# A change to a kernel

A Trainium2 kernel in Tile. Each change is traced through the code before it is run; then its result is given, and at the end why.

## The inputs

From the reference program:

~~~python
D_MODEL = 1024
BATCH = 1
SEQ = 256
DEPTH = 2
EPS = 1e-6
HEAD_DIM = 64
ATTN_PATTERNS = ((128, 1), (512, 4), (2048, 16))
N_ATTN_GROUPS = 3
HEADS_PER_GROUP = 8
N_ATTN_HEADS = N_ATTN_GROUPS * HEADS_PER_GROUP
ATTN_WIDTH = N_ATTN_HEADS * HEAD_DIM
ATTN_OUT_WIDTH = HEADS_PER_GROUP * HEAD_DIM
ROPE_THETA = 10000.0
SSD_WIDTH = 2 * D_MODEL
SSD_HEAD_DIM = 64
SSD_HEADS = SSD_WIDTH // SSD_HEAD_DIM
SSD_GROUPS = 8
SSD_HEADS_PER_GROUP = SSD_HEADS // SSD_GROUPS
SSD_STATE = 128
SSD_CHUNK = 128
SSD_CONV = 4
SSD_XBC_WIDTH = SSD_WIDTH + 2 * SSD_GROUPS * SSD_STATE
LRU_BLOCKS = 16
LRU_BLOCK_WIDTH = 80
LRU_WIDTH = LRU_BLOCKS * LRU_BLOCK_WIDTH
LRU_CONV = 4
LRU_C = 8.0
N_BRANCHES = 3
IN_SPLITS = (ATTN_WIDTH, ATTN_WIDTH, ATTN_WIDTH, SSD_WIDTH, SSD_XBC_WIDTH, SSD_HEADS,
             LRU_WIDTH, LRU_WIDTH, N_BRANCHES * D_MODEL)
IN_COLS = sum(IN_SPLITS)
MOE_GROUPS = 4
EXPERTS_PER_GROUP = 8
N_EXPERTS = MOE_GROUPS * EXPERTS_PER_GROUP
TOP_K = 2
~~~

## The kernel

This version passes the check below. Parts that the changes do not touch are left out, as marked.

~~~python
import math
from collections import deque
from contextlib import ExitStack, nullcontext
import numpy as np
import concourse.bass as bass
import concourse.tile as tile
from concourse import mybir
F32 = mybir.dt.float32
F32R = mybir.dt.float32r
I32 = mybir.dt.int32
AF = mybir.ActivationFunctionType
OP = mybir.AluOpType
AX = mybir.AxisListType
DEPTH = 2
EPS = 1e-6
NEG = -1e30
CAP = 64
SSD_EVERY = 4
N_PAGES, N_HALF = 41, 10
DENSE, BRANCH, OUT, MOE, MOE_END = (4, 8), (99, 9), (99, 3), (99, 4), (99, 18)
Q0, K0, V0, Z0, X0, DT0, LG0, LX0, MG0 = 0, 1536, 3072, 4608, 6656, 10752, 10784, 12064, 13344
def _chunks():
    ch = []
    def put(kind, i, c0, n=512):
        ch.append((kind, i, [(c0, c0 + n)]))
    b0, c0 = X0 + 2048, X0 + 3072
    for s in range(2):
        put("B", s, b0 + 512 * s)
        put("C", s, c0 + 512 * s)
        put("X", 2 * s, X0 + 1024 * s)
        put("X", 2 * s + 1, X0 + 1024 * s + 512)
    for g in range(3):
        put("v", g, V0 + 512 * g)
    for hp in range(4):
        for kind, base in (("q", Q0), ("k", K0)):
            ch.append((kind, hp, [(base + (8 * g + 2 * hp + j) * 64 + 32 * e, base + (8 * g + 2 * hp + j) * 64 + 32 * e + 32)
                                  for e in range(2) for g in range(3) for j in range(2)]))
    for i in range(4):
        put("z", i, Z0 + 512 * i)
    for n in range(2):
        put("m", (n, 1), MG0 + 1024 + 512 * n)
    put("lx", 0, LX0)
    put("lx", 1, LX0 + 512)
    ch.append(("lxg", 0, [(LX0 + 1024, LX0 + 1280), (LG0, LG0 + 256)]))
    put("lg", 0, LG0 + 256)
    put("lg", 1, LG0 + 768)
    for b in (0, 2):
        for n in range(2):
            put("m", (n, b), MG0 + 1024 * b + 512 * n)
    return ch
CHUNKS = _chunks()
CHUNK_W = [sum(hi - lo for lo, hi in pieces) for _, _, pieces in CHUNKS]
CHUNK_AT = [1024 * sum(CHUNK_W[:i]) for i in range(len(CHUNKS) + 1)]
def _straddles(i):
    return 0 < i < 10 and (128 * i) % 80 != 0
LRU_B = [0]
for _i in range(10):
    LRU_B.append(LRU_B[-1] + (4 if _straddles(_i) else 2))
_COLS = {}
_nc = 0
# ... lines 61 to 64 left out
NCOL = _nc
MODC = _COLS["cw"][0]
_CONST = {}
def _consts():
    i = np.arange(128)
    parts = []
    def put(name, a):
        off = sum(p.shape[1] for p in parts)
        _CONST[name] = (off, off + a.shape[1])
        parts.append(np.ascontiguousarray(a, dtype=np.float32))
    le = (i[:, None] <= i[None, :]).astype(np.float32)
    put("ident", np.eye(128))
    put("le", le)
    put("ones", np.ones((128, 1)))
    put("gt", 1.0 - le)
    put("sel", i[:, None] % 32 == 0)
    put("fold", i[:, None] % 32 == np.arange(32)[None, :])
    put("freq", np.broadcast_to((np.float32(10000.0) ** (-np.arange(32, dtype=np.float32) / np.float32(32)))[None],
# ... lines 83 to 92 left out
CONSTS = _consts()
EARLY = _CONST["mask"][0]
def bc(ap, shape):
    return ap.to_broadcast(shape)
class Pages:
    def __init__(self, pool, n):
        self.pool, self.n, self.live, self.on_free = pool, n, 0, None
        self.peak = 0
    def get(self, shape, dtype, name):
        assert self.live < self.n, name
        self.live += 1
        self.peak = max(self.peak, self.live)
        return self.pool.tile(shape, dtype, name=name, tag="page")
    def free(self, n=1):
        self.live -= n
        if self.on_free:
            self.on_free()
class Ring:
    def __init__(self, nc, pages, loads):
        self.nc, self.pages, self.loads = nc, pages, deque(loads)
        self.ready = deque()
        self.reserve = 0
        self.ahead = 8
        pages.on_free = self.pump
        self.on = False
    def start(self):
        self.on = True
        self.pump()
    def pump(self):
        while self.on and self.loads and len(self.ready) < self.ahead and self.pages.live < self.pages.n - self.reserve:
            self.issue()
    def issue(self):
        shape, src = self.loads.popleft()
        t = self.pages.get(shape, F32, "w")
        self.last = self.nc.sync.dma_start(t, src).ins
        self.ready.append(t)
    def take(self):
        if not self.ready:
            self.issue()
        t = self.ready.popleft()
        self.pump()
        return t
class Side:
    def __init__(self):
        self.clock, self.threads = 0, []
    def add(self, gen):
        self.threads.append([self.clock, gen])
    def tick(self, most=3):
        self.clock += 1
        n = 0
        for t in list(self.threads):
            if n >= most:
                break
            if t[0] <= self.clock:
                n += 1
                try:
                    t[0] = self.clock + next(t[1])
                except StopIteration:
                    self.threads.remove(t)
    def drain(self, keep=0):
        while len(self.threads) > keep:
            self.tick(99)
def trunk(tc, a, out, dbg=None):
    nc = tc.nc
    ctx = ExitStack()
    with ctx:
        cpool = ctx.enter_context(tc.tile_pool(name="const", bufs=1))
        small = ctx.enter_context(tc.tile_pool(name="small", bufs=1))
        ppool = ctx.enter_context(tc.tile_pool(name="pages", bufs=N_PAGES))
        psum = ctx.enter_context(tc.tile_pool(name="ps", bufs=1, space=bass.MemoryType.PSUM))
        Trunk(tc, nc, a, out, cpool, small, ppool, psum, dbg).run()
class Trunk:
    def __init__(self, tc, nc, a, out, cpool, small, ppool, psum, dbg):
        self.tc, self.nc, self.a, self.out = tc, nc, a, out
        self.cpool, self.small, self.psum = cpool, small, psum
        self.dbg = dbg
        self.pages = Pages(ppool, N_PAGES)
        self.side = Side()
        self.nmain = 0
        self.nsplit = 0
        self.on_pool = False
        self.table_op = None
    def dump(self, name, ap):
        if self.dbg and name in self.dbg:
            self.nc.gpsimd.dma_start(self.dbg[name], ap)
    def const(self, name):
        lo, hi = _CONST[name]
        return self.cn[:, lo:hi]
    def col(self, l, name):
        lo, hi = _COLS[name]
        if lo < MODC:
            return self.modc[:, l, lo:hi]
        assert l == self.cols_of
        return self.cols[:, lo - MODC:hi - MODC]
    def k(self, shape, name, bufs=2, dtype=F32):
        return self.small.tile(shape, dtype, name=name, tag=name, bufs=bufs)
    def half(self, shape, name, dtype=F32):
        return self.small.tile(shape, dtype, name=name, tag="half", bufs=N_HALF)
    def warm(self, f, after):
        t = self.k([128, 1], "warm", 1)
        self.act(t, after, f, scale=0.0)
    def pm(self):
        t = self.psum.tile([128, 512], F32, name="pm", tag="pm", bufs=4)
        return t
    def ps(self):
        t = self.psum.tile([128, 512], F32, name="pside", tag="pside", bufs=4)
        return t
    def after(self, ins):
        return self.tc.issue_after(ins) if ins else nullcontext()
    def mm(self, o, l, r, start=True, stop=True):
        return self.nc.tensor.matmul(o, l, r, start=start, stop=stop, skip_group_check=True)
    def mm3(self, o, lh, ll, rh, rl, start, stop):
        self.mm(o, lh, rh, start, False)
        self.mm(o, lh, rl, False, False)
        self.mm(o, ll, rh, False, stop)
    def tr(self, o, i):
        self.nc.tensor.transpose(o, i, self.ident)
    def act(self, o, i, f, chain=False, **kw):
        if not chain and f in (AF.Copy, AF.Identity, AF.Square):
            self.nc.scalar.activation(out=o, in_=i, func=f, **kw)
            return
        with self.after(self.table_op):
            self.table_op = self.nc.scalar.activation(out=o, in_=i, func=f, **kw).ins
    def copy(self, o, i):
        self.nc.scalar.activation(out=o, in_=i, func=AF.Copy)
    def tt(self, o, x, y, op):
        self.nc.vector.tensor_tensor(out=o, in0=x, in1=y, op=op)
    def ts(self, o, x, s1, op0, s2=None, op1=None):
        if op1 is None:
            self.nc.vector.tensor_scalar(o, x, s1, None, op0=op0)
        else:
            self.nc.vector.tensor_scalar(o, x, s1, s2, op0=op0, op1=op1)
    def stt(self, o, x, s, y, op0, op1):
        self.nc.vector.scalar_tensor_tensor(out=o, in0=x, scalar=s, in1=y, op0=op0, op1=op1)
    def rmax(self, o, x):
        self.nc.vector.tensor_reduce(out=o, in_=x, axis=AX.X, op=OP.max)
    def rsum(self, o, x):
        self.nc.vector.tensor_reduce(out=o, in_=x, axis=AX.X, op=OP.add)
    def split_act(self, hi, lo, src, n=None):
        self.copy(hi, src)
        self.tt(lo, src, hi.bitcast(F32), OP.subtract)
    def run(self):
        nc, a = self.nc, self.a
        self.cn = self.cpool.tile([128, CONSTS.shape[1]], F32, name="cn")
        self.modc = self.cpool.tile([128, DEPTH, MODC], F32, name="modc")
        self.x = [self.pages.get([128, 1024], F32, f"x{b}") for b in range(2)]
        cT = self.cpool.tile([128, 8], F32, name="cT")
        pos = self.cpool.tile([128, 2], I32, name="pos")
        nc.scalar.dma_start(cT, a["c"])
        for b in range(2):
            nc.scalar.dma_start(self.x[b], a["x"][b * 128:(b + 1) * 128])
        nc.scalar.dma_start(self.modc, a["modc"])
        nc.scalar.dma_start(self.cn[:, 0:EARLY], a["consts"][:, 0:EARLY])
        nc.gpsimd.dma_start(pos, a["positions"])
        self.load_cols(0)
        self.ident = self.const("ident")
        self.eps = self.cpool.tile([128, 1], F32, name="eps")
        nc.vector.memset(self.eps, EPS)
        self.ler = self.cpool.tile([128, 128], F32R, name="ler")
        self.oner = self.cpool.tile([128, 1], F32R, name="oner")
        self.gtr = self.cpool.tile([128, 128], F32R, name="gtr")
        self.acol = [self.cpool.tile([128, 32], F32, name=f"acol{l}") for l in range(DEPTH)]
        ca = self.k([128, 8], "ca", 1)
        self.act(ca, cT, AF.Silu)
        self.c32 = self.cpool.tile([128, 8, 32], F32, name="c32")
        nc.vector.tensor_copy(self.c32, bc(ca[:, :, None], [128, 8, 32]))
        self.filler = {}
        jobs = self.jobs = [self.layer_jobs(l) for l in range(DEPTH)]
        loads = []
        for l in range(DEPTH):
            for phase in jobs[l]:
                loads += [j.loads[q] for j, q in phase if q is not None]
            for j in self.filler[l]:
                loads += j.loads
            loads += self.expert_loads(l)
        self.ring = Ring(nc, self.pages, loads)
        self.dense_claim()
        self.ring.reserve, self.ring.ahead = 6, 99
        self.ring.start()
        with self.after(self.ring.last):
            nc.sync.dma_start(self.cn[:, EARLY:], a["consts"][:, EARLY:])
        self.pos_in = pos
        for l in range(DEPTH):
            self.layer(l, jobs[l])
        self.final()
    def load_cols(self, l):
        self.cols = self.k([128, NCOL - MODC], "cols", 1)
        self.rows = self.k([128, 100], "rows", 1)
        self.nc.gpsimd.dma_start(self.cols, self.a["cols"][l])
        self.nc.gpsimd.dma_start(self.rows, self.a["rows"][l])
        self.cols_of = l
    def rope_tables(self, pos):
        nc = self.nc
        pf = self.k([128, 2], "pf", 1)
        nc.vector.tensor_copy(pf, pos)
        self.cos = self.cpool.tile([128, 2, 32], F32, name="cos")
        self.sin = self.cpool.tile([128, 2, 32], F32, name="sin")
        self.nsin = self.cpool.tile([128, 2, 32], F32, name="nsin")
        ang = self.k([128, 2, 32], "ang", 1)
        kk = self.k([128, 2, 32], "angk", 1)
        for b in range(2):
            self.ts(ang[:, b], self.const("freq"), pf[:, b:b + 1], OP.mult)
        big = 12582912.0
        self.ts(kk, ang, 1.0 / (2 * math.pi), OP.mult, big, OP.add)
        self.ts(kk, kk, big, OP.subtract)
        c1 = 6.28125
        c2 = 0.0019350051879882812
        c3 = 2 * math.pi - c1 - c2
        for c in (c1, c2, c3):
            self.stt(ang, kk, -c, ang, OP.mult, OP.add)
        self.ts(ang, ang, math.pi - 1e-6, OP.min, -(math.pi - 1e-6), OP.max)
        self.act(self.sin, ang, AF.Sin)
        self.stt(kk, ang, -1.0, ang, OP.mult, OP.max)
        self.ts(kk, kk, -1.0, OP.mult, math.pi / 2, OP.add)
        self.act(self.cos, kk, AF.Sin)
        self.ts(self.nsin, self.sin, -1.0, OP.mult)
    def ada_job(self, l, n, kind, i):
        return Job(self, "ada", [([128, 2, 512], self.a["ada_w"][l, n, q]) for q in range(4)], (l, n, kind, i))
    def gate_page(self, l, i):
        g = self.gate[l, i] = self.pages.get([128, 1024], F32, "gate")
        src = self.a["ada_b"][l:l + 1, (2 + 3 * i) * 1024:(3 + 3 * i) * 1024]
        self.nc.gpsimd.dma_start(g, bass.AP(tensor=src.tensor, offset=src.offset, ap=[[0, 128], [1, 1024]]))
    def ada_finish(self, job):
        l, n, kind, i = job.arg
        co = self.half([128, 512], "cond")
        p = job.banks[0] if kind == "c" and l == self.l == 0 and i < 16 else self.ps()
        if kind == "g":
            self.copy(co, job.banks[0])
            if i == 0:
                self.gate_page(l, 0)
            g = self.gate[l, i // 2]
            self.mm(p, bc(self.const("sel"), [128, 128]), co)
            o = g[:, (i % 2) * 512:(i % 2) * 512 + 512]
            self.tt(o, p, o, OP.add)
            return
        self.nc.vector.transpose(out=co, in_=job.banks[0])
        for b in range(4):
            self.mm(p[32 * b:32 * b + 32, 0:4], self.const("fold"), co.rearrange("p (t b r) -> p b t r", t=4, b=4)[:, b, :, 0])
        o = self.acol[l][:, i:i + 4]
        bias = {0: "bsc1", 8: "bsh1", 16: "bsc2", 24: "bsh2"}[i - i % 8]
        b = self.col(l, bias)[:, i % 8:i % 8 + 4]
        self.tt(o, p[:, 0:4], b, OP.add)
        if i < 8 or 16 <= i < 24:
            g = self.col(l, "n1" if i < 8 else "n2")[:, i % 8:i % 8 + 4]
            self.stt(o, o, 1.0, g, OP.add, OP.mult)
    def rstd(self, o, ss, n):
        self.act(o, ss, AF.Sqrt, scale=1.0 / n, bias=self.eps)
        self.nc.vector.reciprocal(o, o)
    def square(self, b, n, ss, junk):
        self.act(junk, self.x[b][:, 512 * n:512 * n + 512], AF.Square, accum_out=ss[:, n:n + 1])
        if n == 0:
            self.ts(ss[:, 0:1], ss[:, 0:1], 1.0 / 1024, OP.mult, EPS, OP.add)
    def rms(self, ss):
        r = self.k([128, 1], "rs", 4)
        self.act(r, ss[:, 1:2], AF.Sqrt, scale=1.0 / 1024, bias=ss[:, 0:1])
        self.nc.vector.reciprocal(r, r)
        return r
    def norm(self, b, junk):
        ss = self.k([128, 2], "ss", 4)
        for n in range(2):
            self.square(b, n, ss, junk[:, 512 * n:512 * n + 512])
        return self.rms(ss)
    def dense_claim(self):
        self.hT, self.hh, self.hl = [[self.pages.get([128, 4, 256], d, n) for h in range(2)]
                                     for n, d in (("hT", F32), ("hh", F32R), ("hl", F32R))]
    def dense_norm(self, l):
        self.dg = []
        for b in range(2):
            d = self.half([128, 128], "dg")
            self.ts(d, self.ident, self.norm(b, self.hh[b].rearrange("p k t -> p (k t)")), OP.mult)
            self.dg.append(d)
    def dense_x(self, h):
        for kp in (2 * h, 2 * h + 1):
            p = self.ps().rearrange("p (k t) -> p k t", k=2)
            for k in range(2):
                kc = 2 * kp + k
                for b in range(2):
                    self.mm(p[:, k, b * 128:(b + 1) * 128], self.x[b][:, kc * 128:(kc + 1) * 128], self.dg[b])
            self.dense_xT[kp] = p
    def dense_T(self, l, h):
        for i in range(2):
            s = slice(2 * i, 2 * i + 2)
            self.modulate(l, 0, 2 * h + i, self.dense_xT[2 * h + i])
            self.split_act(self.hh[h][:, s], self.hl[h][:, s], self.hT[h][:, s])
            self.prepare_to(2 * h + i + 1 if l else i + 1)
        self.pages.free()
    def modulate(self, l, which, kp, p):
        gs = self.acol[l][:, 16 * which:16 * which + 8]
        sh = self.acol[l][:, 16 * which + 8:16 * which + 16]
        for k in range(2):
            kc = 2 * kp + k
            o = self.hT[kc // 4][:, kc % 4]
            if k:
                self.act(o, p[:, k], AF.Identity, scale=gs[:, kc:kc + 1], bias=sh[:, kc:kc + 1])
            else:
                self.ts(o, p[:, k], gs[:, kc:kc + 1], OP.mult, sh[:, kc:kc + 1], OP.add)
    def x_T(self, kp, xn):
        p = self.ps().rearrange("p (k t) -> p k t", k=2)
        for k in range(2):
            kc = 2 * kp + k
            for b in range(2):
                self.tr(p[:, k, b * 128:(b + 1) * 128], xn[b][:, kc * 128:(kc + 1) * 128])
        return p
    def router_start(self, l):
        gs, sh = self.acol[l][:, 16:24], self.acol[l][:, 24:32]
        wr = self.k([128, 8, 36], "wr", 1)
        self.nc.gpsimd.dma_start(wr, self.a["w_router"][l])
        yield 1
        p = self.ps()
        for kc in range(8):
            self.mm(p[:, 0:36], bc(sh[:, kc:kc + 1], [128, 128]), wr[:, kc], kc == 0, kc == 7)
        self.rbias = self.k([128, 36], "rbias", 1)
        self.tt(self.rbias, p[:, 0:36], self.rows[:, 64:100], OP.add)
        self.tt(wr, wr, bc(gs[:, :, None], [128, 8, 36]), OP.mult)
        self.wr = wr
    def logits(self, n):
        if n == 0:
            self.lbank = self.pm()
        for kp in (2 * n, 2 * n + 1):
            p = self.x_T(kp, self.x)
            o = self.hT[kp // 2][:, 2 * (kp % 2):2 * (kp % 2) + 2]
            self.copy(o[:, 0], p[:, 0])
            self.nc.vector.tensor_copy(o[:, 1], p[:, 1])
            for k in range(2):
                kc = 2 * kp + k
                for b in range(2):
                    self.mm(self.lbank[:, b * 36:b * 36 + 36], o[:, k, b * 128:(b + 1) * 128], self.wr[:, kc], kc + b == 0, kc == 7)
    def layer_jobs(self, l):
        a = self.a
        main = []
        extra = [self.ada_job(l, n, "c", i) for i, n in ((16, 8), (20, 9), (24, 6), (28, 7))]
        if l == 0:
            extra += [self.ada_job(1, n, "c", i) for i, n in ((0, 2), (4, 3), (8, 0), (12, 1))]
        gates = [self.ada_job(l, n, "g", i) for i, n in ((0, 4), (1, 5))]
        self.filler[l] = [self.ada_job(l, n, "g", i) for i, n in ((2, 10), (3, 11))]
        for ci, (kind, i, _) in enumerate(CHUNKS):
            w = CHUNK_W[ci]
            at = a["w_in"][l:l + 1, CHUNK_AT[ci]:CHUNK_AT[ci + 1]].rearrange("o (q p k n) -> (o q) p k n", q=4, p=128, k=2)
            main.append(Job(self, "tok" if kind in "qkvm" else "feat", [([128, 2, w], at[q]) for q in range(4)], (l, kind, i), w))
            if ci == (2, 0)[l]:
                main.append(Job(self, "dt", [([128, 8, 32], a["w_dt"][l])], (l,)))
            if kind == "m":
                n, b = i
                lo, hi = {1: (0, 8), 0: (8, 10), 2: (10, 15)}[b]
                main.append(Job(self, "branch", [([128, 2, 512], a["w_br"][l, n, q]) for q in range(lo, hi)], (l, n, b)))
            if kind == "lg" and i == 1:
                main.append(Job(self, "lru", [([128, LRU_B[2 * q + 2] - LRU_B[2 * q], 128],
                                               a["lru_w"][l][:, LRU_B[2 * q]:LRU_B[2 * q + 2]]) for q in range(5)], (l,)))
            if ci >= (2, 0)[l] and extra:
                main.append(extra.pop(0))
            if kind in ("lx", "lxg", "lg") and gates:
                main.append(gates.pop(0))
        assert not extra and not gates
        loads = []
        for h in range(2):
            for n in range(2):
                loads += [([128, 2, 512], a["w_out"][l, n, 2 * h + q]) for q in range(2)]
        main.append(Job(self, "out", loads, (l,)))
        seq = [(j, q) for j in main for q in range(len(j.loads))]
        if l:
            return [seq]
        c = [[(j, q) for q in range(4)] for j in [self.ada_job(0, n, "c", i) for i, n in ((0, 2), (8, 0), (4, 3), (12, 1))]]
        B, C, X = ([(j, q) for q in range(4)] for j in (main[0], main[1], main[2]))
        return [c[0] + c[1][:3] + [(lambda: self.dense_x(0), None)] + c[1][3:],
                B[:2] + C[:1] + c[2] + c[3][:1] + [(lambda: self.dense_x(1), None)] + c[3][1:] + C[1:2] + X[:2],
                B[2:] + C[2:] + X[2:] + seq[12:]]
    def first_part(self, phases):
        l = 0
        self.dense_norm(l)
        self.rope_tables(self.pos_in)
        self.nc.vector.tensor_copy(self.ler, self.const("le"))
        self.nc.vector.tensor_copy(self.gtr, self.const("gt"))
        self.nc.vector.tensor_copy(self.oner, self.const("ones"))
        self.begin(phases[0])
        self.go_on()
        self.ring.ahead, self.ring.reserve = DENSE
        self.begin(phases[1], 0)
        self.dense_T(l, 0)
        self.go_on()
    def layer(self, l, phases):
        self.l = l
        self.dense_xT = {}
        self.layer_start(l)
        if l == 0:
            self.gate = {}
            E = mybir.EngineType
            with self.tc.manual_schedule(engines={E.PE, E.Activation, E.DVE, E.Pool}):
                self.first_part(phases)
        else:
            self.dense_norm(l)
            for h in range(2):
# ... lines 484 to 494 left out
    LEAD = 4
    def begin(self, jobs, lead=LEAD):
        self.seq, self.split_to = jobs, 0
        self.prepare_to(lead)
    def prepare_to(self, n):
        while self.split_to < min(n, len(self.seq)):
            j, q = self.seq[self.split_to]
            if q is not None:
                j.prepare(q)
            self.split_to += 1
# ... lines 505 to 529 left out
    def softplus(self, o, x, n):
        t = self.half([128, 4, n], "sp")
        u, s, q, p = (t[:, i] for i in range(4))
        self.stt(u, x, -1.0, x, OP.mult, OP.max)
        self.act(u, u, AF.Exp, scale=-1.0)
        self.ts(s, u, 2.0, OP.add)
        self.nc.vector.reciprocal(s, s)
        self.tt(s, s, u, OP.mult)
        self.tt(q, s, s, OP.mult)
# ... lines 539 to 544 left out
    def layer_start(self, l):
        self.xbc, self.yT, self.merged, self.rot = {}, {}, {}, {}
        self.lx, self.lg, self.vt = {}, {}, {}
        self.attn_left = 4
        self.ssd_left = 8
        self.dt = None
    def dt_start(self, l, bank):
        t = self.half([128, 256], "dtT")
        self.copy(t, bank[:, 0:256])
        self.side.add(self.dt_part(l, t))
    def dt_part(self, l, dT):
        yield 1
        p = self.ps()
        for b in range(2):
            self.mm(p[:, b * 32:b * 32 + 32], dT[:, b * 128:(b + 1) * 128], self.const("fold"))
        xin = self.k([128, 74], "sp_x", 1)
        rows = self.rows
# ... lines 562 to 579 left out
        p = self.ps()
        self.mm(p[:, 0:32], self.const("gt"), av[:, 0])
        self.dec = self.k([128, 32], "dec", 2)
        self.act(self.dec, p[:, 0:32], AF.Exp)
        self.dump(f"dt{l}", dt)
        self.dt = dt
    def chunk_done(self, job):
        l, kind, i = job.arg
        B = job.banks
# ... lines 589 to 631 left out
        elif kind == "m":
# ... lines 633 to 636 left out
            self.sg = sg
    def conv(self, o, src, w, b):
        self.act(o, src, AF.Identity, scale=w[:, 3:4], bias=b)
        for s in (1, 2, 3):
            self.stt(o[:, s:], src[:, :256 - s], w[:, 3 - s:4 - s], o[:, s:], OP.mult, OP.add)
    def rope(self, src, b):
        o = self.half([128, 6, 2, 32], "rot")
        t = self.half([128, 6, 2, 32], "rott")
        s4 = src[:, 0:384].rearrange("p (e h f) -> p e h f", e=2, h=6)
        self.tt(o.rearrange("p h e f -> p e h f"), s4, bc(self.cos[:, b][:, None, None, :], [128, 2, 6, 32]), OP.mult)
        self.tt(t[:, :, 0], s4[:, 1], bc(self.nsin[:, b][:, None, :], [128, 6, 32]), OP.mult)
        self.tt(t[:, :, 1], s4[:, 0], bc(self.sin[:, b][:, None, :], [128, 6, 32]), OP.mult)
        self.tt(o, o, t, OP.add)
        return o
    def attn_pair(self, l, hp):
        T = {}
# ... lines 653 to 666 left out
        sl = [slice(64 * j, 64 * j + 64) for j in range(2)]
# ... lines 668 to 688 left out
        P = [[Pa[:, j], Pb[j]] for j in range(2)]
# ... lines 690 to 699 left out
        py = self.ps()
# ... lines 701 to 724 left out
    def ssd_groups(self, l, groups):
        yield 1
        while self.dt is None:
            yield 1
        for g in groups:
            self.ssd_group(l, g)
            yield SSD_EVERY
        self.pages.free(2)
    def ssd_group(self, l, g):
        Bt = self.xbc["B", g // 4][:, g % 4]
        Ct = self.xbc["C", g // 4][:, g % 4]
        X = self.xbc["X", g // 2]
        xo = 2 * (g % 2)
        hs = slice(4 * g, 4 * g + 4)
        le = bc(self.const("le")[:, None, :], [128, 4, 128])
        L = self.pages.get([128, 2, 4, 128], F32, "L")
        D = self.pages.get([128, 1024], F32, "D")
# ... lines 742 to 745 left out
        for c in range(2):
            R = self.pages.get([128, 2, 4, 128], F32R, "R")
# ... lines 748 to 765 left out
        E = D[:, 768:1024].rearrange("p (j t) -> p j t", j=2)
# ... lines 767 to 821 left out
    def third(self, u, name, dtype=F32):
        return self.pages.get([128, 4, 256], dtype, name) if u < 2 else self.half([128, 2, 256], name, dtype)
    def lru_gates(self, l, part, w):
# ... lines 825 to 827 left out
        def x(i):
            return self.lx[i // 4][:, i % 4]
        def done(i):
            p = self.lp.pop(i)
            r, ig = self.lr[i // 4][:, i % 4], self.li[i // 4][:, i % 4]
            self.act(r, p[:, 0], AF.Sigmoid, bias=self.col(l, "lbr")[:, i:i + 1])
            self.act(ig, p[:, 1], AF.Sigmoid, bias=self.col(l, "lbi")[:, i:i + 1])
            self.act(self.lt[i // 4][:, i % 4], r, AF.Tanh, scale=self.k8[:, 0, i:i + 1])
            self.tt(ig, ig, x(i), OP.mult)
        for i in (2 * part, 2 * part + 1):
# ... lines 838 to 842 left out
            if off:
                for g in range(2):
                    wo = w[:, b0 + 2 * g + 1]
                    self.mm(p[0:64, g], wo[:, 0:64], x(i - 1), False, True)
                    self.mm(self.lp[i - 1][64:128, g], wo[:, 64:128], x(i), False, True)
            if i:
                done(i - 1)
# ... lines 850 to 853 left out
    def lru(self, l):
        sizes = [4, 4, 2]
        rp, ip, tp = self.lr, self.li, self.lt
        for i in range(10):
            r, t = rp[i // 4][:, i % 4], tp[i // 4][:, i % 4]
            self.act(r, r, AF.Exp, scale=self.k8[:, 1, i:i + 1])
            sq = self.half([128, 256], "lsq")
            self.nc.gpsimd.tensor_tensor(out=sq, in0=r, in1=r, op=OP.mult)
            self.stt(t, sq, 1.0, t, OP.add, OP.mult)
            if i % 2:
# ... lines 864 to 871 left out
        for u in range(3):
            hi, lo = self.third(u, "ylh", F32R), self.third(u, "yll", F32R)
            for t in range(sizes[u]):
                self.nc.vector.tensor_tensor_scan(tp[u][:, t], rp[u][:, t], ip[u][:, t], 0.0, OP.mult, OP.add)
            self.tt(tp[u], tp[u], self.lg[u], OP.mult)
            self.split_act(hi, lo, tp[u])
# ... lines 878 to 884 left out
    def wait(self, b):
        while b not in self.yT:
            self.side.tick(99)
        return self.yT[b]
    def branch_done(self, job):
        l, n, b = job.arg
        B = job.banks
# ... lines 892 to 894 left out
        for t in range(2):
            if b == 1:
                self.stt(mg[:, t], B[t], self.rz[:, t:t + 1], self.sg[:, t], OP.mult, OP.mult)
            else:
                self.tt(self.sg[:, t], B[t], self.sg[:, t], OP.mult)
                self.tt(mg[:, t], mg[:, t], self.sg[:, t], OP.add)
        self.pages.free()
        if n == 1:
            self.pages.free(2 * min(len(self.yT[b][0]), 2 if b == 2 else 4))
        if b == 2:
            self.dump(f"merged{l}_{n}", mg)
# ... lines 906 to 920 left out
    def out_half(self, job, n):
        g = self.gate[job.arg[0], 0]
        sl = slice(512 * n, 512 * n + 512)
        for b in range(2):
            t = self.half([128, 512], "ot")
            self.tt(t, job.banks[2 * n + b], g[:, sl], OP.mult)
            self.tt(self.x[b][:, sl], self.x[b][:, sl], t, OP.add)
        if n == 0:
            self.ss = [self.k([128, 2], "ss", 4) for b in range(2)]
        for b in range(2):
            self.square(b, n, self.ss[b], self.half([128, 512], "sq"))
        self.logits(n)
    def out_done(self, job):
        self.out_half(job, 1)
        self.pages.free(5)
    def expert_loads(self, l):
        a, out = self.a, []
        for i in range(16):
            for w, nq in (("exp_g", 4), ("exp_u", 4), ("exp_d", 4)):
                for q in range(nq):
                    for e in (2 * i, 2 * i + 1):
                        out.append(([128, 2, 512], a[w][l, e, q]))
        return out
    def route(self, l, r):
        nc = self.nc
        gl = self.k([128, 2, 4], "rgl", 1)
        le = self.k([128, 2, 4, 8], "rle", 1)
        for o, lo, hi in ((gl, 0, 4), (le.rearrange("p b g e -> p b (g e)"), 4, 36)):
            for b in range(2):
                self.stt(o[:, b], self.lbank[:, 36 * b + lo:36 * b + hi], r[b], self.rbias[:, lo:hi], OP.mult, OP.add)
        self.dump(f"lg{l}", le)
        le = le.rearrange("p b g e -> p (b g) e")
        m = self.k([128, 2, 1], "rm", 1)
        oh = self.k([128, 2, 4], "roh", 1)
        eg = self.k([128, 2, 4], "reg", 1)
        pg = self.k([128, 2, 1], "rpg", 1)
        m1 = self.k([128, 8, 1], "rm1", 1)
        m2 = self.k([128, 8, 1], "rm2", 1)
        o1 = self.k([128, 8, 8], "ro1", 1)
        o2 = self.k([128, 8, 8], "ro2", 1)
        lx = self.k([128, 8, 8], "rlx", 1)
        def first_max(o, x, mx, wts, r, n):
            t = self.k([128, r, 1], f"rfm{r}", 2)
            self.rmax(mx, x)
            yield
            self.tt(o, x, bc(mx, [128, r, n]), OP.is_equal)
            yield
            self.tt(o, o, bc(wts[:, None, :], [128, r, n]), OP.mult)
            yield
            self.rmax(t, o)
            yield
            self.tt(o, o, bc(t, [128, r, n]), OP.is_equal)
            yield
        def experts():
            yield from first_max(o1, le, m1, self.const("w8"), 8, 8)
            self.stt(lx, o1, -3e38, le, OP.mult, OP.add)
            yield
            yield from first_max(o2, lx, m2, self.const("w8"), 8, 8)
        def groups():
            yield from first_max(oh, gl, m, self.const("w4"), 2, 4)
            self.tt(eg, gl, bc(m, [128, 2, 4]), OP.subtract)
            yield
            self.act(eg, eg, AF.Exp)
            yield
            self.rsum(pg, eg)
            yield
        both = [experts(), groups()]
        while both:
            for g in list(both):
                if next(g, both) is both:
                    both.remove(g)
        r4 = lambda ap: ap.rearrange("p (b g) e -> p b g e", b=2)
        A = self.k([128, 2, 4, 8], "rA", 1, F32R)
        self.tt(lx, o1, o2, OP.add)
        self.tt(A, r4(lx), bc(oh[:, :, :, None], [128, 2, 4, 8]), OP.mult)
        Af = A.rearrange("p b g e -> p (b g e)")
        p2, p3 = self.ps(), self.ps()
        ones = bc(self.oner, [128, 128])
        self.mm(p2[:, 0:64], self.ler, Af, True, False)
        self.mm(p2[:, 32:64], ones, Af[:, 0:32], False, True)
        for b in range(2):
            self.mm(p3[:, 0:32], ones, Af[:, 32 * b:32 * b + 32], b == 0, b == 1)
        w1 = self.k([128, 2, 4], "rw1", 1)
        w2 = self.k([128, 2, 4], "rw2", 1)
        e2 = self.k([128, 8, 1], "re2", 1)
        self.tt(e2, m2, m1, OP.subtract)
        self.act(e2, e2, AF.Exp)
        self.warm(AF.Silu, e2[:, 0])
        e4 = e2.rearrange("p (b g) e -> p b (g e)", b=2)
        self.ts(w1, e4, 1.0, OP.add)
        self.tt(w1, w1, bc(pg, [128, 2, 4]), OP.mult)
        nc.vector.reciprocal(w1, w1)
        self.tt(w1, w1, oh, OP.mult)
        self.tt(w2, w1, e4, OP.mult)
        W = self.W = self.k([128, 2, 32], "rW", 1)
        r8 = lambda ap: bc(ap.rearrange("p b g -> p (b g)")[:, :, None], [128, 8, 8])
        self.tt(o1, o1, r8(w1), OP.mult)
        self.tt(o2, o2, r8(w2), OP.mult)
        self.tt(W.rearrange("p b (g e) -> p (b g) e", g=4), o1, o2, OP.add)
        self.pos = self.k([128, 2, 32], "rpos", 1)
        self.tt(self.pos.rearrange("p b e -> p (b e)"), p2[:, 0:64], Af.bitcast(F32), OP.mult)
        self.wo = self.k([128, 2, 32], "rwo", 1)
        self.most = self.k([128, 1], "rmost", 1, I32)
        mf = self.k([128, 1], "rmf", 1)
        def rest():
            self.stt(self.wo, self.pos, float(CAP) + 0.5, W, OP.is_gt, OP.mult)
            self.rmax(mf, p3[:, 0:32])
            nc.vector.tensor_copy(self.most, mf)
        return rest
    def moe(self, l):
        nc, ring, pages = self.nc, self.ring, self.pages
        xn = self.xn
        r = []
        for b in range(2):
            r.append(self.rms(self.ss[b]))
        for b in range(2):
            self.act(xn[b], self.x[b], AF.Copy, True, scale=r[b])
        self.warm(AF.Exp, r[1])
        for j in self.filler[l]:
            for q in range(4):
                j.prepare(q)
                j.product(q)
            j.finish()
        rest = self.route(l, r)
        pages.free(2)
        acol = self.acol[l]
# ... lines 1047 to 1049 left out
        def gather(i):
            SS = self.half([128, 2, 2, 128], "S")
            S, Sw = SS[:, 0], SS[:, 1]
            at = [(b, e, slice(64 * e, 64 * e + 64), self.pos[:, b, 2 * i + e:2 * i + e + 1]) for b in range(2) for e in range(2)]
            for b, e, sl, pe in at:
                self.ts(S[:, b, sl], self.const("slot"), pe, OP.is_equal)
            for b, e, sl, pe in at:
                self.ts(Sw[:, b, sl], self.const("slot"), pe, OP.is_equal, self.W[:, b, 2 * i + e:2 * i + e + 1], OP.mult)
            xe = pages.get([128, 8, 128], F32, "xe")
            for h in range(2):
# ... lines 1060 to 1064 left out
                for k in range(4):
                    kc = 4 * h + k
                    if k % 2:
                        self.act(xe[:, kc], p[:, k], AF.Identity, scale=gs[:, kc:kc + 1], bias=sh[:, kc:kc + 1])
                    else:
                        self.ts(xe[:, kc], p[:, k], gs[:, kc:kc + 1], OP.mult, sh[:, kc:kc + 1], OP.add)
            p = self.ps()
            for b in range(2):
                self.tr(p[:, b * 128:(b + 1) * 128], Sw[:, b])
            SwT = self.half([128, 2, 128], "SwT")
            nc.vector.tensor_copy(SwT.rearrange("p b t -> p (b t)"), p[:, 0:256])
            st[i] = (xe, SwT)
        def up_part(i):
# ... lines 1078 to 1089 left out
            pages.free()
            av = self.half([128, 512], "ea")
            self.act(av, pb[0], AF.Silu)
            self.tt(av, av, pb[1], OP.mult)
            return av
        def turn(av):
            p = self.ps()
            for k in range(4):
                self.tr(p[:, k * 128:(k + 1) * 128], av[:, k * 128:(k + 1) * 128])
            aT = self.half([128, 4, 128], "eaT")
            self.copy(aT.rearrange("p k s -> p (k s)"), p)
            return aT
        def down_part(i, aT, last=False):
            ye = pages.get([128, 1024], F32, "ye")
            for n in range(2):
                p = self.pm()
                for q in range(2):
# ... lines 1107 to 1111 left out
                    pages.free(2)
                sl = slice(512 * n, 512 * n + 512)
                self.tt(ye[:, sl], p, g2[:, sl], OP.mult)
                if last:
                    combine(i, ye, n)
            return ye
        def combine(i, ye, n):
            SwT = st[i][1]
            sl = slice(512 * n, 512 * n + 512)
            for b in range(2):
                p = self.ps()
                self.mm(p, SwT[:, b], ye[:, sl])
                self.tt(self.x[b][:, sl], self.x[b][:, sl], p, OP.add)
            if n:
                pages.free()
# ... lines 1127 to 1131 left out
        for i in range(16):
# ... lines 1133 to 1152 left out
            if i == 15 and l + 1 < DEPTH:
                self.on_pool = True
                self.begin(self.jobs[l + 1][-1], 2)
                self.on_pool = False
        pages.free(3)
    def overflow(self, l, xn):
        nc, tc, a = self.nc, self.tc, self.a
        flag = nc.values_load(self.most[0:1, 0:1], min_val=0, max_val=256)
        with tc.If(flag > CAP):
# ... lines 1162 to 1164 left out
            with tc.For_i(0, 32, 1) as e:
                self.table_op = None
                pw = {}
                for w in ("exp_g", "exp_u"):
                    pw[w] = [self.pm(), self.pm()]
                    for q in range(4):
                        t = self.pages.pool.tile([128, 2, 512], F32, name="ow", tag="page")
                        nc.sync.dma_start(t, a[w][l, bass.ds(e, 1), q].rearrange("o p k n -> (o p) k n"))
                        for k in range(2):
                            kc = 2 * q + k
# ... lines 1175 to 1177 left out
                for b in range(2):
                    av = self.half([128, 512], "oa")
                    self.act(av, pw["exp_g"][b], AF.Silu)
                    self.tt(av, av, pw["exp_u"][b], OP.mult)
                    p = self.ps()
                    for k in range(4):
                        self.tr(p[:, k * 128:(k + 1) * 128], av[:, k * 128:(k + 1) * 128])
                    t = self.half([128, 4, 128], "oaT")
                    self.copy(t.rearrange("p k s -> p (k s)"), p)
                    aT.append(t)
                for n in range(2):
                    pd = [self.pm(), self.pm()]
                    for q in range(2):
                        t = self.pages.pool.tile([128, 2, 512], F32, name="ow", tag="page")
                        nc.sync.dma_start(t, a["exp_d"][l, bass.ds(e, 1), 2 * n + q].rearrange("o p k n -> (o p) k n"))
                        for k in range(2):
                            kc = 2 * q + k
                            for b in range(2):
                                self.mm(pd[b], aT[b][:, kc], t[:, k], kc == 0, kc == 3)
                    sl = slice(512 * n, 512 * n + 512)
                    for b in range(2):
                        t = self.half([128, 512], "oy")
                        self.tt(t, pd[b], self.gate[l, 1][:, sl], OP.mult)
                        self.stt(self.x[b][:, sl], t, self.wo[:, b, bass.ds(e, 1)], self.x[b][:, sl], OP.mult, OP.add)
            self.pages.free(2)
    def final(self):
        nc = self.nc
        fg = self.pages.get([128, 1024], F32, "fg")
        src = self.a["final_g"]
        nc.gpsimd.dma_start(fg, bass.AP(tensor=src.tensor, offset=src.offset, ap=[[0, 128], [1, 1024]]))
        for b in range(2):
            o = self.pages.get([128, 1024], F32, "o")
            r = self.norm(b, o)
            for n in range(2):
                sl = slice(512 * n, 512 * n + 512)
                self.stt(o[:, sl], self.x[b][:, sl], r, fg[:, sl], OP.mult, OP.mult)
                nc.sync.dma_start(self.out[b * 128:(b + 1) * 128, sl], o[:, sl])
class Job:
    def __init__(self, T, kind, loads, arg, width=512):
        self.T, self.kind, self.loads, self.arg, self.width = T, kind, loads, arg, width
        self.hl = {}
    def prepare(self, q):
        T = self.T
        w = T.ring.take()
        if self.kind in ("ada", "lru", "dt"):
            self.hl[q] = w
            return
        shape = self.loads[q][0]
        hi = T.pages.get(shape, F32R, "wh")
        lo = T.pages.get(shape, F32R, "wl")
        if self.kind == "branch" and self.arg[2] == 1:
            s = T.col(self.arg[0], "sn")
            for k in range(2):
                c = s[:, 2 * q + k:2 * q + k + 1]
                T.act(hi[:, k], w[:, k], AF.Copy, scale=c)
                T.stt(lo[:, k], w[:, k], c, hi[:, k].bitcast(F32), OP.mult, OP.subtract)
        else:
            T.copy(hi, w)
            T.nsplit += 1
            eng = T.nc.gpsimd if T.nsplit % 2 == 0 or T.on_pool else T.nc.vector
            eng.tensor_tensor(out=lo, in0=w, in1=hi.bitcast(F32), op=OP.subtract)
        T.pages.free()
        self.hl[q] = (hi, lo)
    def product(self, q):
# ... lines 1242 to 1246 left out
        if self.kind == "ada":
            if q == 0:
                self.banks = [T.ps() if self.arg[0] == T.l == 0 and self.arg[2] == "c" and self.arg[3] < 16 else T.pm()]
            p, w = self.banks[0], self.hl[q]
            for k in range(2):
                kc = 2 * q + k
                r, j = divmod(kc, 4)
                T.mm(p[32 * j:32 * j + 32], T.c32[:, kc], w[:, k], r == 0, r == 1)
            T.pages.free()
            return
# ... lines 1257 to 1266 left out
        if self.kind == "feat":
            if q == 0:
                self.banks = [T.ps(), T.ps()] if self.arg == (0, "X", 0) else [T.pm(), T.pm()]
            for t in range(4):
                o = self.banks[t // 2][:, (t % 2) * 256:(t % 2) * 256 + 256]
                for k in range(2):
                    kc = 2 * q + k
                    hh, hl = T.hh[kc // 4][:, kc % 4], T.hl[kc // 4][:, kc % 4]
                    ts = slice(t * 128, t * 128 + 128)
                    T.mm3(o, hi[:, k, ts], lo[:, k, ts], hh, hl, kc == 0 and t % 2 == 0, kc == 7)
        elif self.kind == "out":
            if q == 0:
                self.banks = []
            if q in (0, 2):
                self.banks += [T.pm() if q == 0 else T.ps() for _ in range(2)]
            h, n, k0 = q // 4, (q // 2) % 2, q % 2
            yh, yl = T.wait(3 + h)
            for b in range(2):
                bs = slice(b * 128, b * 128 + 128)
                for k in range(2):
                    kc = 2 * k0 + k
                    T.mm3(self.banks[2 * n + b], yh[0][:, kc, bs], yl[0][:, kc, bs], hi[:, k], lo[:, k],
                          h == 0 and kc == 0, h == 1 and kc == 3)
            if q == 6:
                T.out_half(self, 0)
        else:
            if q == 0:
                self.banks = [T.pm(), T.pm()]
            for b in range(2):
                bs = slice(b * 128, b * 128 + 128)
                for k in range(2):
                    kc = 2 * q + k
                    if self.kind == "tok":
                        yh, yl = T.hh, T.hl
                    else:
                        yh, yl = T.wait(self.arg[2])
                    T.mm3(self.banks[b][:, 0:self.width], yh[kc // 4][:, kc % 4, bs], yl[kc // 4][:, kc % 4, bs], hi[:, k], lo[:, k],
                          kc == 0, kc == 2 * nq - 1)
        T.pages.free(2)
    def finish(self):
        T = self.T
        if self.kind in ("lru", "dt"):
            return
        {"ada": T.ada_finish, "tok": T.chunk_done, "feat": T.chunk_done, "branch": T.branch_done,
         "out": T.out_done}[self.kind](self)
def _tiles(w, rows, n):
    lead = w.shape[:-2]
    k = len(lead)
    w = w.reshape(lead + (rows // 256, 2, 128, n, 512))
    return np.ascontiguousarray(w.transpose(tuple(range(k)) + (k + 3, k, k + 2, k + 1, k + 4)))
def lay_out(inp):
    L = DEPTH
    f = {k: np.asarray(v) for k, v in inp.items()}
    def cols(v):
        return v.reshape(L, -1, 128).transpose(0, 2, 1)
# ... lines 1322 to 1328 left out
    row = np.concatenate([f["ssd_dt_bias"], f["ssd_a_log"], f["router_bg"], f["router_be"].reshape(L, 32)], axis=1)
# ... lines 1330 to 1341 left out
        at, before = slice(128 * i, 128 * i + 128), slice(128 * i - 128, 128 * i)
# ... lines 1343 to 1370 left out
def kernel(**inputs):
# ... lines 1372 to 1375 left out
    for name, arr in lay_out(inputs).items():
        arrays[f"in_{name}_dram"] = arr
        args[name] = nc.dram_tensor(f"in_{name}_dram", arr.shape, mybir.dt.from_np(arr.dtype), kind="ExternalInput").ap()
    out = nc.dram_tensor("out_0_dram", (256, 1024), F32, kind="ExternalOutput").ap()
# ... lines 1380 to 1384 left out
~~~

## The check

Each version is built for the chip and then run in the instruction-level simulator with its race detector on. The run must end, and the outputs must be finite and agree with the reference within bounds. A version can fail by a data race, a semaphore race, a deadlock, NaN or inf, wrong values, a read of memory that it has not written, or a refusal by the build. The simulator fills memory that was never written with NaN and refuses most reads of bytes that still belong to an earlier tile. Tile gives a tile its slot at its first write; tiles of one tag take their slots in the order in which the code first writes them, while other ready work may be reordered; a deadlock over slots is found when the kernel is built.

## Change 1, to the kernel above

~~~diff
--- before.py
+++ after.py
@@ -16,7 +16,7 @@
 NEG = -1e30
 CAP = 64
 SSD_EVERY = 4
-N_PAGES, N_HALF = 41, 10
+N_PAGES, N_HALF = 42, 11
 DENSE, BRANCH, OUT, MOE, MOE_END = (4, 8), (99, 9), (99, 3), (99, 4), (99, 18)
 Q0, K0, V0, Z0, X0, DT0, LG0, LX0, MG0 = 0, 1536, 3072, 4608, 6656, 10752, 10784, 12064, 13344
 def _chunks():
@@ -255,7 +255,7 @@
         ca = self.k([128, 8], "ca", 1)
         self.act(ca, cT, AF.Silu)
         self.c32 = self.cpool.tile([128, 8, 32], F32, name="c32")
-        nc.vector.tensor_copy(self.c32, bc(ca[:, :, None], [128, 8, 32]))
+        self.ca = ca
         self.filler = {}
         jobs = self.jobs = [self.layer_jobs(l) for l in range(DEPTH)]
         loads = []
@@ -288,8 +288,8 @@
         self.cos = self.cpool.tile([128, 2, 32], F32, name="cos")
         self.sin = self.cpool.tile([128, 2, 32], F32, name="sin")
         self.nsin = self.cpool.tile([128, 2, 32], F32, name="nsin")
-        ang = self.k([128, 2, 32], "ang", 1)
-        kk = self.k([128, 2, 32], "angk", 1)
+        t = self.half([128, 2, 2, 32], "ang")
+        ang, kk = t[:, 0], t[:, 1]
         for b in range(2):
             self.ts(ang[:, b], self.const("freq"), pf[:, b:b + 1], OP.mult)
         big = 12582912.0
@@ -311,7 +311,12 @@
     def gate_page(self, l, i):
         g = self.gate[l, i] = self.pages.get([128, 1024], F32, "gate")
         src = self.a["ada_b"][l:l + 1, (2 + 3 * i) * 1024:(3 + 3 * i) * 1024]
-        self.nc.gpsimd.dma_start(g, bass.AP(tensor=src.tensor, offset=src.offset, ap=[[0, 128], [1, 1024]]))
+        if i == 0:
+            self.nc.gpsimd.dma_start(g, bass.AP(tensor=src.tensor, offset=src.offset, ap=[[0, 128], [1, 1024]]))
+        else:
+            self.nc.gpsimd.dma_start(g[0:1], src)
+    def spread(self, p, row, start=True):
+        self.mm(p, self.const("le")[0:1], row, start, True)
     def ada_finish(self, job):
         l, n, kind, i = job.arg
         co = self.half([128, 512], "cond")
@@ -321,9 +326,13 @@
             if i == 0:
                 self.gate_page(l, 0)
             g = self.gate[l, i // 2]
-            self.mm(p, bc(self.const("sel"), [128, 128]), co)
             o = g[:, (i % 2) * 512:(i % 2) * 512 + 512]
-            self.tt(o, p, o, OP.add)
+            self.mm(p, bc(self.const("sel"), [128, 128]), co, True, i < 2)
+            if i < 2:
+                self.tt(o, p, o, OP.add)
+            else:
+                self.spread(p, o[0:1], False)
+                self.copy(o, p)
             return
         self.nc.vector.transpose(out=co, in_=job.banks[0])
         for b in range(4):
@@ -459,6 +468,7 @@
     def first_part(self, phases):
         l = 0
         self.dense_norm(l)
+        self.nc.vector.tensor_copy(self.c32, bc(self.ca[:, :, None], [128, 8, 32]))
         self.rope_tables(self.pos_in)
         self.nc.vector.tensor_copy(self.ler, self.const("le"))
         self.nc.vector.tensor_copy(self.gtr, self.const("gt"))
@@ -943,8 +953,12 @@
         return out
     def route(self, l, r):
         nc = self.nc
+        R = self.half([128, 8, 64], "route")
+        W, self.pos, self.wo = (R[:, i].rearrange("p (b e) -> p b e", b=2) for i in range(3))
+        self.W = W
+        le = R[:, 3].rearrange("p (b g e) -> p b g e", b=2, g=4)
+        o1, o2, lx = (R[:, i].rearrange("p (g e) -> p g e", e=8) for i in range(4, 7))
         gl = self.k([128, 2, 4], "rgl", 1)
-        le = self.k([128, 2, 4, 8], "rle", 1)
         for o, lo, hi in ((gl, 0, 4), (le.rearrange("p b g e -> p b (g e)"), 4, 36)):
             for b in range(2):
                 self.stt(o[:, b], self.lbank[:, 36 * b + lo:36 * b + hi], r[b], self.rbias[:, lo:hi], OP.mult, OP.add)
@@ -956,9 +970,6 @@
         pg = self.k([128, 2, 1], "rpg", 1)
         m1 = self.k([128, 8, 1], "rm1", 1)
         m2 = self.k([128, 8, 1], "rm2", 1)
-        o1 = self.k([128, 8, 8], "ro1", 1)
-        o2 = self.k([128, 8, 8], "ro2", 1)
-        lx = self.k([128, 8, 8], "rlx", 1)
         def first_max(o, x, mx, wts, r, n):
             t = self.k([128, r, 1], f"rfm{r}", 2)
             self.rmax(mx, x)
@@ -1012,14 +1023,11 @@
         nc.vector.reciprocal(w1, w1)
         self.tt(w1, w1, oh, OP.mult)
         self.tt(w2, w1, e4, OP.mult)
-        W = self.W = self.k([128, 2, 32], "rW", 1)
         r8 = lambda ap: bc(ap.rearrange("p b g -> p (b g)")[:, :, None], [128, 8, 8])
         self.tt(o1, o1, r8(w1), OP.mult)
         self.tt(o2, o2, r8(w2), OP.mult)
         self.tt(W.rearrange("p b (g e) -> p (b g) e", g=4), o1, o2, OP.add)
-        self.pos = self.k([128, 2, 32], "rpos", 1)
         self.tt(self.pos.rearrange("p b e -> p (b e)"), p2[:, 0:64], Af.bitcast(F32), OP.mult)
-        self.wo = self.k([128, 2, 32], "rwo", 1)
         self.most = self.k([128, 1], "rmost", 1, I32)
         mf = self.k([128, 1], "rmf", 1)
         def rest():
@@ -1203,8 +1211,11 @@
     def final(self):
         nc = self.nc
         fg = self.pages.get([128, 1024], F32, "fg")
-        src = self.a["final_g"]
-        nc.gpsimd.dma_start(fg, bass.AP(tensor=src.tensor, offset=src.offset, ap=[[0, 128], [1, 1024]]))
+        nc.gpsimd.dma_start(fg[0:1], self.a["final_g"])
+        for n in range(2):
+            p, sl = self.ps(), slice(512 * n, 512 * n + 512)
+            self.spread(p, fg[0:1, sl])
+            self.copy(fg[:, sl], p)
         for b in range(2):
             o = self.pages.get([128, 1024], F32, "o")
             r = self.norm(b, o)
~~~

### Trace

1. Hunks in order.
- `N_PAGES, N_HALF = 42, 11`: one more 4096-byte slot under tag `page`, one more 2048-byte slot under tag `half`.
- - `run`: the copy into `self.c32` leaves, `self.ca = ca` takes its place.
- `rope_tables`: `ang` and `kk` become views of one `half` tile [128,2,2,32].
- `gate_page`: for i != 0, only row 0 of the page is loaded.
- `spread`: new matmul with K=1, lhsT `const("le")[0:1]`.
- `ada_finish`, kind "g": i >= 2 adds the bias row in PSUM, then copies to the gate page.
- `first_part`: the `c32` copy comes after `dense_norm`.
- `route`: `le`, `o1`, `o2`, `lx`, `W`, `pos`, `wo` become slices of a `half` tile R [128,8,64].
- `final`: `fg` loads one row, then two `spread` matmuls and copies.

2. Space. Pages and halves now take 42·4096 + 11·2048 = 194560 bytes per partition, 6144 more than before. The removed `small` tiles are nine of 256 bytes each: `ang`, `angk`, `le`, `o1`, `o2`, `lx`, `rW`, `rpos`, `rwo`, or 2304 bytes. Net growth is 3840 bytes. The Trainium skill's SBUF page gives about 208 KiB usable, leaving about 18,300 bytes for const and small tiles. Widths of `cn`, `modc` and `cols` depend on lines left out, so the total cannot be formed. Visible items such as `c32` 1024, trig 768, `ler` and `gtr` 1024, `wr` 1152 and `rows` 400 are far below 18,300. This stays a residual risk, not a finding.

3. `c32`. Is it read before its write? Its readers are the `ada` products, `T.mm(..., T.c32[:, kc], ...)`. In layer 0, `first_part` runs `dense_norm`, then the copy, then `begin(phases[0])` and `go_on()`. `dense_norm` uses `x`, `ident` and halves, not `c32`. For an `ada` job `prepare` only stores the page. The ring start in `run` issues DMA only. `ca` has one tile under tag "ca", written by the Silu in `run`, and its slot is not asked for again. For its data the copy waits on that Silu alone, which precedes it and depends on `cT`; in manual order on the vector engine it also stands behind the vector instructions of `dense_norm`. Closed by the copy's place before `begin(phases[0])`.

4. `rope_tables`. `t[:, 0]` and `t[:, 1]` are each [128,2,32], 512 bytes in all, inside a 2048-byte slot. `ang[:, b]` is [128,32], matching `freq`. `kk` is first written by `self.ts(kk, ang, ...)` before any read, and `ang` is written for b=0 and b=1 first. Can the slot starve under manual schedule? The halves alive are two `dg` tiles, kept until `dense_x(1)`, plus this one, of 11. Its last access is the second Sin, which needs only `ang`, `kk` and the table chain. No wait points at a later half, so no cycle forms.

5. The gate page for i = 1. Filler jobs carry i = 2 and 3, so `self.gate[l, i // 2]` is `gate[l, 1]`. The caller of `gate_page(l, 1)` is in a part left out; the existing lookup needs it before the filler jobs finish. `g[0:1]` is [1,1024], and `src` is `ada_b[l:l+1, 5120:6144]`, also [1,1024]. Are rows 1..127 read before a write? For i=2, o = `g[:, 0:512]`, and only `o[0:1]` is read by the matmul; `self.copy(o, p)` then writes all 128 rows of columns 0..511. For i=3 the columns are 512..1023; row 0 there still holds the DMA's data, because the i=2 copy covered other columns. Later readers, such as `self.gate[l, 1][:, sl]` in `overflow`, come after `j.finish()`. Tile orders the copy after the matmul read both through p and through o. Closed for memory.

6. The arithmetic. `le` is `i[:, None] <= i[None, :]`, so row 0 is 0 <= j, all ones. lhsT [1,128] and rhs [1,512] give [128,512], with every row equal to the bias row. The first matmul runs `start=True, stop=False`; the second has `start=False, stop=True`. The Trainium skill's PSUM page says the first clears the bits over the bank and quadrants and writes 512 columns with bits set, so the second adds over all 128 partitions. Both operands are F32, like the `sel` matmul. For i < 2, `True, i < 2` yields stop=True and the former `tt` remains, with the whole page loaded by the i == 0 branch.

7. Could the K=128 and K=1 matmuls collide in one bank? The PSUM page warns of different row tiles writing one bank at once. The K=128 operand starts at partition 0 and takes all rows; the K=1 operand also starts at partition 0, so both need row group 0. They are not disjoint row tiles that could run side by side, and the TensorE page says matmuls start and complete in program order. The scalar copy reads a bank that Tile guards. Closed by the common start partition.

8. `route`, shapes. R has 8·64 floats = 2048 bytes, one half slot exactly. `R[:, i]` is [128,64]; `W`, `pos`, `wo` become [128,2,32] from i=0..2, `le` is i=3 as [128,2,4,8], and `o1`, `o2`, `lx` are i=4..6 as [128,8,8]. Slice 7 is neither written nor read. The later rearranges, `"p b (g e) -> p (b g) e"` on W and `"p b e -> p (b e)"` on pos, join contiguous strides. `self.pos` does not clash with the positions input, which is `self.pos_in`. `W` is written by `self.tt(W.rearrange(...), o1, o2, OP.add)`, `pos` by the `tt` with p2, and `wo` in `rest`, before the code in `overflow` that reads it. The call of `rest` is in a part left out and is not altered by the diff.

9. Does holding R starve tag `half`? R's first write is the `stt` into `le`; its last readers are `gather(15)` through `pos` and `W`, and `overflow` through `wo`. It occupies one slot for all sixteen trips, leaving 10 of 11, the former total. Are slots dealt round robin, so that a held tile would block? Tile takes slots from a free pool; the `x` pages, live for the whole kernel under tag `page`, could not exist otherwise. R's inputs, `lbank`, `r` and `rbias`, depend on no later half, so it does not wait behind its own successors. In `overflow` each trip needs `oa`, two `oaT` and `oy`, well below 10. In the next layer R is freed after the last `wo` reader. Closed by `N_HALF` = 11.

10. `self.wo[:, b, bass.ds(e, 1)]` now indexes a rearranged view. The view keeps one plain stride per dimension. The scalar is still one fp32 value per partition.

11. Pages. `pump` compares with `self.pages.n - self.reserve`, so a 42nd page allows one more load ahead while the same reserve stays. No count of `free` changes.

12. `final`. `fg[0:1]` is written by DMA; for n=0 and n=1 `spread` reads `fg[0:1, sl]` and the copy writes `fg[:, sl]`, all rows, before the `stt` reads. The two column ranges are disjoint, so n=1 finds its row intact. The shape of the source `self.a["final_g"]` is set in `lay_out`, in lines left out. A flat (1024,) array might be refused. Nothing printed decides that, so it remains open.

13. Weighing. No ordering, slot or value fault followed from the printed lines. The open points are the `final_g` shape and the unseen space total, both build refusals if they bite. The riskiest new access is the read of `gate[l, 1]` after only row 0 is loaded; `self.copy(o, p)` closes it by filling all rows. The forecast is that the version passes.

Verdict before the run: it passes the check (chance of passing: 83 in 100).

### Result

The version passed the check.

## Why change 1 passed

A near version deadlocked:

~~~text
DeadlockException: Deadlock detected!
Tile oa_9052 (needed by I-8957, BassTileConditionalBlock from kernel.py::1159) is waiting for a slot of tag 'half' of pool 'small' (bufs=10); only 3 of that tag's slots are held (by SwT_8748, SwT_8914, route_6392), but this control-flow block can't start until as many are free as its body uses.
If the tiles on a line above must be live at the same time, raise bufs= for their tag or give some of them another tag.
  line 1378, in kernel: with tile.TileContext(nc) as tc:
~~~

From that version to this one (the hunks that bear on the fault; 5 others are left out):

~~~diff
--- before.py
+++ after.py
@@ -17,5 +17,5 @@
 CAP = 64
 SSD_EVERY = 4
-N_PAGES, N_HALF = 43, 10
+N_PAGES, N_HALF = 42, 11
 DENSE, BRANCH, OUT, MOE, MOE_END = (4, 8), (99, 9), (99, 3), (99, 4), (99, 18)
 Q0, K0, V0, Z0, X0, DT0, LG0, LX0, MG0 = 0, 1536, 3072, 4608, 6656, 10752, 10784, 12064, 13344
~~~

The place most likely to break is the `half` tag at `with tc.If(flag > CAP):` in `overflow`. R is new there: `self.half([128, 8, 64], "route")` must live until the body reads `self.wo`, so it stays held when the block is entered.

The message gives the rule: the block "can't start until as many are free as its body uses". The printed body creates eight `half` tiles: `oa` and `oaT` for each of two `b`, and `oy` for two `n` times two `b`.

The message lists three held slots: `SwT_8748`, `SwT_8914`, `route_6392`. With `bufs=10`, 7 are free, which is short of 8. With `N_HALF` at 11, 8 are free, which fits with nothing spare if the left-out lines add none.

The passing kernel before change 1 kept `wo`, `pos` and `W` under tags of their own, so two `SwT` slots (likely the same pair) left 8 of 10. The line that keeps this version right is `N_PAGES, N_HALF = 42, 11`. The near diff's five other hunks are not printed, so whether they touch a `half` tile cannot be read here; that the slot count alone cures it is not run, though the arithmetic fits. The build raised this deadlock, so no program reached a chip.

The trace in hindsight. Step 9 decided it: R leaves "10 of 11, the former total", closed by `N_HALF` = 11.

The same step is false at "each trip needs `oa`, two `oaT` and `oy`, well below 10". The printed body makes two `oa`, two `oaT` and four `oy`, eight in all, and by the message all eight must be free at block entry. With three slots held, 8 of 11 are free: the margin is zero. The step never counted the two `SwT` tiles.

Step 13 named the gate page as riskiest; the near run points to the slots.

The pass settles the open doubts of steps 2 and 12: the space fits and `final_g` is accepted. Steps 5 and 8 rested in part on left-out lines, the caller of `gate_page(l, 1)` and the call of `rest`.

To carry over. When a change moves a long-lived tile into a shared tag, count the slots held at each control-flow block and add the tiles of that tag the block's body creates: here, by the message, the block could not start until as many were free as its body uses.
